# A change to a kernel

A Trainium2 kernel in raw Bass. Each change is traced through the code before it is run; then its result is given, and at the end why.

## The inputs

From the reference program:

~~~python
D_MODEL = 1024
BATCH = 1
SEQ = 256
DEPTH = 1
ATTN_GROUPS = ((128, 1), (512, 4), (2048, 16))
N_ATTN_GROUPS = len(ATTN_GROUPS)
ATTN_HEADS = 8
ATTN_HEAD_DIM = D_MODEL // 16
ATTN_GROUP_WIDTH = ATTN_HEADS * ATTN_HEAD_DIM
ATTN_QKV_WIDTH = N_ATTN_GROUPS * ATTN_GROUP_WIDTH
RET_HEADS = 4
RET_KEY_DIM = D_MODEL // 8
RET_VALUE_DIM = 2 * RET_KEY_DIM
RET_QK_WIDTH = RET_HEADS * RET_KEY_DIM
RET_V_WIDTH = RET_HEADS * RET_VALUE_DIM
RET_CHUNK = 128
N_BRANCHES = 2
IN_SPLITS = (ATTN_QKV_WIDTH, ATTN_QKV_WIDTH, ATTN_QKV_WIDTH,
             RET_QK_WIDTH, RET_QK_WIDTH, RET_V_WIDTH, RET_V_WIDTH,
             D_MODEL, D_MODEL)
IN_WIDTH = sum(IN_SPLITS)
N_EXPERT_GROUPS = 4
EXPERTS_PER_GROUP = 8
N_EXPERTS = N_EXPERT_GROUPS * EXPERTS_PER_GROUP
TOP_K_IN_GROUP = 2
EXPERT_FF = D_MODEL // 2
EPS = 1e-6
kernel_name = "hybrid_dilated_attn_retention_hmoe_block"
_drawn_inputs = setup_inputs
def setup_inputs(seed: int = 0) -> dict:
    key = jax.random.key(seed)
    ks = jax.random.split(key, 16)
    f32 = jnp.float32
    nrm = lambda k, shape, fan_in: jax.random.normal(k, shape, f32) * (fan_in ** -0.5)
    gain = lambda k, shape: 1.0 + 0.01 * jax.random.normal(k, shape, f32)
    return {
        "x": jax.random.normal(ks[0], (BATCH, SEQ, D_MODEL), f32),
        "g_mix": gain(ks[1], (DEPTH, D_MODEL)),
        "w_in": nrm(ks[2], (DEPTH, D_MODEL, IN_WIDTH), D_MODEL),
        "w_attn_branch": nrm(ks[3], (DEPTH, ATTN_GROUP_WIDTH, D_MODEL), ATTN_GROUP_WIDTH),
        "w_ret_branch": nrm(ks[4], (DEPTH, RET_V_WIDTH, D_MODEL), RET_V_WIDTH),
        "w_out": nrm(ks[5], (DEPTH, D_MODEL, D_MODEL), D_MODEL),
        "g_ffn": gain(ks[6], (DEPTH, D_MODEL)),
        "w_group_router": nrm(ks[7], (DEPTH, D_MODEL, N_EXPERT_GROUPS), D_MODEL),
        "b_group_router": 0.01 * jax.random.normal(ks[8], (DEPTH, N_EXPERT_GROUPS), f32),
        "w_expert_router": nrm(ks[9], (DEPTH, D_MODEL, N_EXPERTS), D_MODEL),
        "b_expert_router": 0.01 * jax.random.normal(ks[10], (DEPTH, N_EXPERTS), f32),
        "w_gate": nrm(ks[11], (DEPTH, N_EXPERTS, D_MODEL, EXPERT_FF), D_MODEL),
        "w_up": nrm(ks[12], (DEPTH, N_EXPERTS, D_MODEL, EXPERT_FF), D_MODEL),
        "w_down": nrm(ks[13], (DEPTH, N_EXPERTS, EXPERT_FF, D_MODEL), EXPERT_FF),
        "g_final": gain(ks[14], (D_MODEL,)),
    }
def setup_inputs(seed=0):
    import zlib
    import numpy as np
    out = dict(_drawn_inputs(seed))
    spreads = {}
    factors = {'b_group_router': 3.907, 'b_expert_router': 8.0, 'g_final': 33.124, 'g_ffn': 3.133}
    for name, (base, spread) in spreads.items():
        noise = np.random.default_rng([zlib.crc32(name.encode()), seed]).standard_normal(out[name].shape)
        drawn = base * np.exp(spread * noise) if base else spread * noise
        out[name] = __import__('jax').numpy.asarray(drawn.astype(out[name].dtype))
    for name, factor in factors.items():
        out[name] = (out[name] * factor).astype(out[name].dtype)
    return out
~~~

## The kernel

This version passes the check below. Parts that the changes do not touch are left out, as marked.

~~~python
from contextlib import ExitStack
import numpy as np
import concourse.bass as bass
from concourse import mybir
ALU = mybir.AluOpType
ACT = mybir.ActivationFunctionType
AX_X = mybir.AxisListType.X
F32 = mybir.dt.float32
F32R = mybir.dt.float32r
I32 = mybir.dt.int32
U32 = mybir.dt.uint32
BF16 = mybir.dt.bfloat16
P = 128
# ... lines 14 to 21 left out
TEAM = 4
MASKED = -1e30
def chain(eng, sem, base):
    count = [0]
    def link(ins):
        count[0] += 1
        ins.then_inc(sem, 1)
        eng.wait_ge(sem, base + count[0])
    return link, count
def hybrid_block(nc, x, g_mix, w_in, w_attn, w_ret, w_out, g_ffn, w_router, b_router,
                 w_gate, w_up, w_down, g_final, out):
    T, D = x.shape
    TT = T // P
    KT = D // P
# ... lines 36 to 39 left out
    E, _, FF = w_gate.shape
    FT = FF // P
    NP = E // TEAM
    PAIRS = HEADS // 2
    NR = N_GROUPS + E
    ROUNDS = T // SLOTS
    PASSES = ROUNDS * NP
    CH = 4
    HALF = D // 2
# ... lines 49 to 56 left out
    COL_GR = COL_GA + D
# ... lines 58 to 61 left out
    wg_v = w_gate.rearrange("e (p k) f -> e p (k f)", k=KT)
    wu_v = w_up.rearrange("e (p k) f -> e p (k f)", k=KT)
    wd_v = w_down.rearrange("e (p c) d -> e p (c d)", p=P)
    attn_v = [w_in_v[:, :, c:c + NG * AW].rearrange("p k (g n) -> p k g n", g=NG) for c in (COL_Q, COL_K, COL_V)]
    qk_v = w_in_v[:, :, COL_RQ:COL_RV].rearrange("p k (h n) -> p k h n", h=2)
    gates_v = w_in_v[:, :, COL_GA:COL_GA + 2 * D].rearrange("p k (h n) -> p k h n", h=2)
    x_v = x.rearrange("(a p) d -> p a d", p=P)
    out_v = out.rearrange("(a p) d -> p a d", p=P)
    with ExitStack() as ctx:
        def sb(name, shape, dt=F32):
            return ctx.enter_context(nc.sbuf_tensor(name, shape, dt))
        def sem(name):
            return ctx.enter_context(nc.semaphore(name))
        ps = ctx.enter_context(nc.psum_tensor("ps", [P, 8, 512], F32))
        RAW = 1024
        ring_at = -(-nc.sbuf_base // 32) * 32
        ring = sb("ring", [P, 6, 4096])
        split = nc.alloc_sbuf_tensor_at("split", [P, CH, 2, RAW], F32R, offset=ring_at + 4096 * 4)
        low_part = nc.alloc_sbuf_tensor_at("low_part", [P, CH, RAW], F32R, offset=ring_at)
        high_part = nc.alloc_sbuf_tensor_at("high_part", [P, CH, RAW], F32R, offset=ring_at + 4096 * 4)
        store_at = -(-nc.sbuf_base // 32) * 32
        store = sb("store", [P, 4096])
        xs = store[:, 0:TT * D].rearrange("p (a d) -> p a d", a=TT)
        oAT = nc.alloc_sbuf_tensor_at("oAT", [P, 2, PAIRS, T], F32R, offset=store_at + 4 * TT * D)
        hn_at = -(-nc.sbuf_base // 32) * 32
        hn = sb("hn", [P, TT, KT, P])
        merged_hi = nc.alloc_sbuf_tensor_at("merged_hi", [P, KT, T], F32R, offset=hn_at)
        hT_at = -(-nc.sbuf_base // 32) * 32
        hT = sb("hT", [P, 2, KT, T], F32R)
        hT_slot = nc.alloc_sbuf_tensor_at("hT_slot", [P, 4096], F32, offset=hT_at)
        gain = sb("gain", [P, D])
        ident = sb("ident", [P, P])
        before = sb("before", [P, P], BF16)
        ones = sb("ones", [P, P], BF16)
        ident_b = sb("ident_b", [NP, NP], BF16)
# ... lines 97 to 99 left out
        gain_s = sb("gain_s", [P, KT])
        d3_at = -(-nc.sbuf_base // 32) * 32
# ... lines 102 to 104 left out
        d3_home = nc.alloc_sbuf_tensor_at("d3_home", [P, 2 * D], F32, offset=d3_at)
# ... lines 106 to 118 left out
        UC = [NG * T, NG * P]
        work_at = -(-nc.sbuf_base // 32) * 32
        work = sb("work", [P, 4 * (UC[0] + UC[1])])
        def carve(at):
            def take(n):
                at[0] += n
                return work[:, at[0] - n:at[0]]
            return take
        take = carve([0])
        probs = [take(UC[u // 2]) for u in range(4)]
        probsT = [take(UC[u // 2]) for u in range(4)]
        take = carve([0])
        junk = take(D)
        dist_i = take(T).bitcast(I32)
        resid_i = take(T).bitcast(I32)
        resid_f = take(T)
        dist = take(T)
        all_ones = take(P)
        spread = take(T).rearrange("p (a q) -> p a q", a=TT)
        roots = take(T)
        normed = hn[:, :, :, :].rearrange("p a k q -> p (a k q)").rearrange("p (k t) -> p k t", k=KT)
        take = carve([0])
        qkR = take(4 * T).rearrange("p (a t) -> p a t", a=4)
        attR = [take(3 * P) for _j in range(2)]
        vR, swish = (mid[:, a:a + TT * 2 * RV].rearrange("p (a n) -> p a n", a=TT) for a in (0, TT * 2 * RV))
        take = carve([3072])
        oR = take(TT * 2 * RV).rearrange("p (a n) -> p a n", a=TT)
        take = carve([0])
        merged = take(KT * T).rearrange("p (k t) -> p k t", k=KT)
        merged_lo = nc.alloc_sbuf_tensor_at("merged_lo", [P, KT, T], F32R, offset=work_at + 4 * KT * T)
        take = carve([0])
        x2 = take(TT * D).rearrange("p (a d) -> p a d", a=TT)
        h2T = take(KT * T).rearrange("p (k t) -> p k t", k=KT)
        take = carve([0])
# ... lines 153 to 164 stand in the diff
        oRT_at = -(-nc.sbuf_base // 32) * 32
        oRT = sb("oRT", [P, 2, 2 * RET_HEADS, T], F32R)
        oRT_slot = nc.alloc_sbuf_tensor_at("oRT_slot", [P, 4096], F32, offset=oRT_at)
        spare = sb("spare", [P, 4096])
        stats = sb("stats", [P, 2 * TT, 6])
# ... lines 170 to 175 stand in the diff
        ra = sb("ra", [P, TT, NR])
        rb = sb("rb", [P, TT, NR])
        r1 = sb("r1", [P, 12, TT])
        top = sb("top", [P, TT, 8])
        top_at = sb("top_at", [P, TT, 8], U32)
# ... lines 181 to 185 left out
        pos = sb("pos", [P, TT, E])
        fuller = sb("fuller", [NP, 1])
        begun = sb("begun", [NP, ROUNDS])
        rounds = sb("rounds", [NP, 1], BF16)
        sched = sb("sched", [1, 2, NP], I32)
# ... lines 191 to 200 stand in the diff
        s_wr = sem("s_wr")
        s_gk = sem("s_gk")
        s_mix = sem("s_mix")
        dist_done, dil_done, bias_done = sem("dist_done"), sem("dil_done"), sem("bias_done")
        ones_done, spread_done, roots_psum, roots_ev, normed_done = (sem("ones_done"), sem("spread_done"), sem("roots_psum"),
                                                                     sem("roots_ev"), sem("normed_done"))
        wr_ready = sem("wr_ready")
        proj_done, x2_ev = sem("proj_done"), sem("x2_ev")
# ... lines 209 to 215 stand in the diff
        s_out = sem("s_out")
        last_down = {f: sem(f"last_down{f}") for f in (1, 2)}
        last_down_h = [sem(f"last_down_h{h}") for h in range(2)]
        stream_half, sq_half, ms_half = sem("stream_half"), sem("sq_half"), sem("ms_half")
        const_ready = sem("const_ready")
# ... lines 221 to 247 left out
        b_hi, b_ready = sem("b_hi"), sem("b_ready")
        logits_done, gexp, e2exp = sem("logits_done"), sem("gexp"), sem("e2exp")
        d_route = sem("d_route")
        weighted = sem("weighted")
# ... lines 252 to 260 stand in the diff
        down_done = [sem(f"down_done{h}") for h in range(2)]
        yS_ev = [sem(f"yS_ev{h}") for h in range(2)]
        stream_done = sem("stream_done")
        weighed = [sem(f"weighed{t}") for t in range(TT)]
        fin = [sem(f"fin{t}") for t in range(TT)]
        GI = D // 256
# ... lines 267 to 273 left out
        W_A, W_R, W_G, W_B = 2 * NG * P, 4 * RV, 2 * 512, D
        def raw(s, n):
            return ring[:, 0, s * RAW:s * RAW + n]
        def parts(s, n, steps, in_place=False):
            both = (high_part[:, s, 0:n], low_part[:, s, 0:n]) if in_place else (split[:, s, 0, 0:n], split[:, s, 1, 0:n])
            return [one.rearrange("p (k n) -> p k n", k=steps) for one in both]
        def is_in_place(Q):
            return isinstance(Q, int) and Q >= Q_GATE
# ... lines 282 to 289 stand in the diff
            return ps[:, b, 0:n]
        def banks(b, n=1024):
            return ps[:, b:b + 2, :].rearrange("p b n -> p (b n)")[:, 0:n]
        def s_cols(u):
            return (banks(4, UC[0]), banks(2, UC[0]), bank(6, UC[1]), bank(7, UC[1]))[u]
        block = ctx.enter_context(nc.Block())
        @block.sync
        def _(sp):
# ... lines 298 to 310 left out
            def columns_of(view, n_parts, width, i):
                def piece(s, m):
                    dst = raw(s, 2 * n_parts * width).rearrange("p (k g n) -> p k g n", k=2, g=n_parts)
                    return dst[:, m], view[:, 2 * s + m, :, bass.ds(i * width, width)]
                return piece
            def plain_columns(col, width, i):
                def piece(s, m):
                    dst = raw(s, 2 * width).rearrange("p (k n) -> p k n", k=2)
                    return dst[:, m], w_in_v[:, 2 * s + m, bass.ds(col + i * width, width)]
                return piece
            def full_rows(view, c):
                def piece(s, m):
                    return raw(s, D)[:, m * HALF:(m + 1) * HALF], view[:, c + s, m * HALF:(m + 1) * HALF]
                return piece
            def quarter(slot, src, i):
                sp.dma_start(slots[slot][:, bass.ds(i * 1024, 1024)], src).then_inc(early, 16)
            def load_pair(i):
                load_quad(3 * i, columns_of(attn_v[0], NG, P, i))
                quarter(3, wg_v[0][:, bass.ds(i * 1024, 1024)], i)
                load_quad(3 * i + 1, columns_of(attn_v[1], NG, P, i))
                quarter(4, wg_v[1][:, bass.ds(i * 1024, 1024)], i)
                load_quad(3 * i + 2, columns_of(attn_v[2], NG, P, i))
                quarter(5, wg_v[2][:, bass.ds(i * 1024, 1024)], i)
                quarter(10, wg_v[3][:, bass.ds(i * 1024, 1024)], i)
# ... lines 335 to 342 left out
            sp.sem_inc(gate_loaded, 64)
            def first_home(f):
                row = slice(f * D, (f + 1) * D)
                sp.dma_start(d3_home[:, row], wd_v[3][:, row]).then_inc(early, 16)
            def expert(view, p, j):
                e = TEAM * p + j
                return view[e] if isinstance(e, int) else view[bass.ds(e, 1)].rearrange("e p n -> (e p) n")
            def load_whole(p, view, at, js, loaded):
                for j in js:
                    sp.dma_start(slots[at[j]], expert(view, p, j)).then_inc(loaded, 16)
# ... lines 353 to 356 left out
            quarter(U_AT[3], wu_v[3][:, bass.ds(0, 1024)], 0)
            with sp.Fori(1, GI) as i:
                load_quad(Q_GATE + i, columns_of(gates_v, 2, 256, i), after_use=True)
                quarter(U_AT[3], wu_v[3][:, bass.ds(i * 1024, 1024)], i)
            first_home(1)
            load_quad(Q_ATTN, full_rows(wattn_v, 0), after_use=True)
            load_quad(Q_WRET, full_rows(wret_v, 0), after_use=True, fill=(D_AT[1], wd_v[1], (0, None, 1, None)))
            quarter(D_AT[0], wd_v[0][:, bass.ds(2048, 1024)], 2)
            load_quad(Q_WRET + 1, full_rows(wret_v, CH), after_use=True, fill=(D_AT[1], wd_v[1], (2, None, 3, None)))
            quarter(D_AT[0], wd_v[0][:, bass.ds(3072, 1024)], 3)
            sp.wait_ge(bA_ev, KT // 2)
# ... lines 368 to 387 stand in the diff
                sp.wait_ge(chunk_used, CH * (Q_OUT + 1) + s + 1)
                words = slice(s * RAW, (s + 1) * RAW)
                for j in (1, 2):
# ... lines 391 to 431 stand in the diff
                for j in range(TEAM):
                    last_piece(j, 3 * D + h * HALF, HALF, last_down_h[h])
            for t in range(TT):
                for h in range(2):
                    sp.wait_ge(fin[t], h + 1)
                    cols = slice(h * HALF, (h + 1) * HALF)
# ... lines 438 to 440 left out
        def _(pool):
# ... lines 442 to 469 left out
            pool.affine_select(out=ident_b[:, :], in_=ident_b[:, :], compare_op=ALU.not_equal, fill=1.0, base=0,
                               pattern=[[-1, NP]], channel_multiplier=1).then_inc(const_ready, 1)
            pool.wait_ge(const_ready, 2)
            inv_root(0)
            for g, (window, _dil) in enumerate(GROUPS):
# ... lines 475 to 492 left out
        def _(act):
# ... lines 494 to 510 left out
            act.activation(roots, bank(4, T), ACT.Copy).then_inc(roots_ev, 1)
# ... lines 512 to 515 left out
            def attention(i, n_next):
# ... lines 517 to 534 left out
                at = slice(i, i + 1) if isinstance(i, int) else bass.ds(i, 1)
                act.activation(oAT[:, 0, at, :].rearrange("p a t -> p (a t)"), bank(4, T), ACT.Copy).then_inc(aoT_hi, 1)
# ... lines 537 to 547 left out
            for i in range(TWOS):
# ... lines 549 to 556 left out
                else:
                    act.dma_start(gain_k[:, :], g_ffn.rearrange("(k p) -> p k", p=P),
                                  allow_slow_non_contiguous=True).then_inc(s_gk, 16)
                    act.dma_start(gain_s[:, :], g_ffn.rearrange("(p k) -> p k", k=KT)).then_inc(s_gk, 16)
# ... lines 561 to 608 left out
            def one_pass(n):
                act.wait_ge(gate_done, n + 1)
                act.activation(sg, bank(2), ACT.Silu).then_inc(silu_done, 1)
                act.wait_ge(hidT_done, n + 1)
                act.activation(hidT.rearrange("p f s -> p (f s)"), bank(0), ACT.Copy).then_inc(hidT_ev, 1)
                for h in range(2):
                    act.wait_ge(down_done[h], n + 1)
                    act.activation(yS[:, h * HALF:(h + 1) * HALF], bank(2 + h), ACT.Copy).then_inc(yS_ev[h], 1)
# ... lines 617 to 641 left out
        def _(dve):
# ... lines 643 to 659 left out
            for g in range(1, NG):
                link(dve.tensor_single_scalar(resid_i, dist_i, GROUPS[g][1] - 1, ALU.bitwise_and))
                link(dve.tensor_copy(resid_f, resid_i))
                dve.scalar_tensor_tensor(bias_t[:, g, :], resid_f, MASKED, dist, ALU.mult, ALU.add).then_inc(dil_done, 1)
                dve.wait_ge(dil_done, g)
            for t in range(TT):
                dve.wait_ge(sq_done, t + 1)
                dve.tensor_scalar(ms[:, 0, t:t + 1], ss[:, 0, t:t + 1], 1.0 / D, EPS, ALU.mult, ALU.add).then_inc(ms_done, 1)
                dve.wait_ge(rstd_done, t + 1)
                dve.tensor_scalar(spread[:, t, :], ident[:, :], rstd[:, 0, t:t + 1], None, ALU.mult).then_inc(spread_done, 1)
# ... lines 670 to 672 left out
            def norm_columns(m):
                dve.wait_ge(hT_psum, 3 if m < 2 else 4)
                for k in (2 * m, 2 * m + 1):
                    dve.scalar_tensor_tensor(normed[:, k, :], ps[:, k // 2, (k % 2) * T:(k % 2 + 1) * T], mix_k[:, k:k + 1],
                                             roots, ALU.mult, ALU.mult).then_inc(normed_done, 1)
# ... lines 678 to 693 left out
            def attention(i, n_next):
# ... lines 695 to 701 left out
                def normalise(u):
# ... lines 703 to 705 left out
                    dve.tensor_scalar(probs[u], probs[u], rden[:, u:u + 1], None, ALU.mult).then_inc(ap_norm, 1)
                for u in range(4):
                    span = T if u < 2 else P
                    dve.wait_ge(as_done, 4 * i + u + 1)
                    dve.scalar_tensor_tensor(probs[u].rearrange("p (g s) -> p g s", g=NG),
                                             bias_t[:, :, T - span:T], slope[:, u % 2:u % 2 + 1],
                                             s_cols(u).rearrange("p (g s) -> p g s", g=NG),
                                             ALU.mult, ALU.add).then_inc(as_chain, 1)
# ... lines 714 to 719 left out
                dve.tensor_scalar(slope[:, :], slope[:, :], 2.0 ** (-16.0 / HEADS), None, ALU.mult).then_inc(slope_chain, 1)
# ... lines 721 to 728 left out
                at = slice(i, i + 1) if isinstance(i, int) else bass.ds(i, 1)
# ... lines 730 to 742 left out
            for i in range(TWOS):
# ... lines 744 to 780 left out
                dve.tensor_tensor(oR, oR, swish, ALU.mult).then_inc(r_out, 1)
                low(Q_RET + 3 + 3 * i, 3, n_next)
            for q in range(GI):
                for s in range(CH):
                    low(Q_GATE + 1 + q, s, W_G if q < GI - 1 else W_B)
                if q == 0:
# ... lines 787 to 789 left out
                    dve.tensor_tensor(wr[:, :, :], wr[:, :, :], gain_k[:, :].unsqueeze(2).to_broadcast([P, KT, NR]),
                                      ALU.mult).then_inc(wr_ready, 1)
# ... lines 792 to 794 left out
            for b in range(KT // 2):
# ... lines 796 to 799 left out
                dve.tensor_tensor(merged[:, 2 * b:2 * b + 2, :], ps[:, 4 + b, :].rearrange("p (c t) -> p c t", c=2),
                                  gateA[:, 2 * b:2 * b + 2, :], ALU.mult).then_inc(bA_ev, 1)
# ... lines 802 to 804 left out
            def weigh_branch(u):
# ... lines 806 to 811 left out
                dve.tensor_tensor(gateR[:, tiles, :], ps[:, 0:KT // 2, :].rearrange("p b (c t) -> p (b c) t", c=2)[:, tiles, :],
                                  gateR[:, tiles, :], ALU.mult).then_inc(b_tmp, 1)
            def add_branch(u):
                tiles = slice(*MERGED[u])
                dve.wait_ge(b_tmp, u + 1)
                dve.tensor_tensor(merged[:, tiles, :], merged[:, tiles, :], gateR[:, tiles, :], ALU.add).then_inc(b_sum, 1)
            def merged_low(u):
                tiles = slice(*MERGED[u])
# ... lines 820 to 844 left out
            for t in range(TT):
                for h in range(2):
# ... lines 847 to 850 left out
                    cols = slice(h * HALF, (h + 1) * HALF)
                    dve.tensor_tensor(x2[:, t, cols], bank(4 + 2 * t + h), xs[:, t, cols], ALU.add).then_inc(x2_ev, 1)
# ... lines 853 to 856 left out
            for t in range(TT):
                dve.wait_ge(sq_done, TT + t + 1)
                dve.tensor_scalar(ms[:, 1, t:t + 1], ss[:, 1, t:t + 1], 1.0 / D, EPS, ALU.mult,
                                  ALU.add).then_inc(ms_done, 1)
            dve.wait_ge(rstd_done, 2 * TT)
            dve.wait_ge(logits_done, 1)
            dve.wait_ge(const_ready, 9)
            def per_row(k, n):
                return r1[:, k, :].unsqueeze(2).to_broadcast([P, TT, n])
            lp = ps[:, 0, 0:TT * 64].rearrange("p (a n) -> p a n", a=TT)[:, :, 0:NR]
            dve.scalar_tensor_tensor(lg[:, 0, :], lp[:, 0, :], rstd[:, 1, 0:1], br[:, :], ALU.mult, ALU.add)
            link(dve.scalar_tensor_tensor(lg[:, 1, :], lp[:, 1, :], rstd[:, 1, 1:2], br[:, :], ALU.mult, ALU.add))
            gl, el = lg[:, :, 0:N_GROUPS], lg[:, :, N_GROUPS:NR]
            rga, rgb = ra[:, :, 0:N_GROUPS], rb[:, :, 0:N_GROUPS]
            ids = rev_ids[:, 0:N_GROUPS].unsqueeze(1).to_broadcast([P, TT, N_GROUPS])
            link(dve.tensor_reduce(r1[:, 0, :], gl, AX_X, ALU.max))
            link(dve.tensor_tensor(rgb, gl, per_row(0, N_GROUPS), ALU.is_equal))
            link(dve.tensor_tensor(rgb, rgb, ids, ALU.mult))
            link(dve.tensor_reduce(r1[:, 1, :], rgb, AX_X, ALU.max))
            link(dve.tensor_tensor(rgb, rgb, per_row(1, N_GROUPS), ALU.not_equal))
            for t in range(TT):
                el_g = lg[:, t, N_GROUPS:NR].rearrange("p (g n) -> p g n", g=N_GROUPS)
                ins = dve.scalar_tensor_tensor(el_g, rgb[:, t, :].unsqueeze(2).to_broadcast([P, N_GROUPS, PER_GROUP]), MASKED,
                                               el_g, ALU.mult, ALU.add)
# ... lines 881 to 885 left out
            for place, oh in ((0, oh1), (1, oh2)):
                ins = dve.tensor_tensor(oh[:, :, :], expert_ids[:, :].unsqueeze(1).to_broadcast([P, TT, E]),
                                        top_at[:, :, place:place + 1].to_broadcast([P, TT, E]), ALU.is_equal)
# ... lines 889 to 896 left out
            dve.scalar_tensor_tensor(pos[:, :, :], pp, 1.0, sel[:, :, :], ALU.add, ALU.mult).then_inc(weighted, 1)
            dve.wait_ge(weighted, 1)
            def each(table, t, p):
                return table[:, t, bass.ds(TEAM * p, TEAM)].unsqueeze(2).to_broadcast([P, TEAM, SLOTS])
            def place_tokens(p, at):
                for t in range(TT):
                    dve.tensor_tensor(onehot[:, t, :].rearrange("p (j s) -> p j s", j=TEAM),
                                      slot_ids[:, bass.ds(at, SLOTS)].unsqueeze(1).to_broadcast([P, TEAM, SLOTS]),
                                      each(pos, t, p), ALU.is_equal).then_inc(P_built, 1)
            def weigh_tokens(p, n):
                dve.wait_ge(P_built, TT * n + TT)
                for t in range(TT):
# ... lines 909 to 917 stand in the diff
            def finish_pass(n):
                dve.wait_ge(silu_done, n + 1)
                dve.wait_ge(up_done, n + 1)
                dve.tensor_tensor(hid, sg, bank(3), ALU.mult).then_inc(hid_ready, 1)
                dve.wait_ge(pgt_done, n + 1)
                dve.tensor_copy(gatedT[:, :], bank(1, T)).then_inc(pgt_ev, 1)
            place_tokens(0, 0)
            dve.wait_ge(cnt_done, 1)
            link(dve.tensor_reduce(fuller[:, :], ps[0:NP, 2, 0:TEAM], AX_X, ALU.max))
            dve.tensor_scalar(first_team[:, :], fuller[0:1, :], float(SLOTS), None, ALU.is_le).then_inc(first_ready, 1)
            dve.wait_ge(first_ready, 1)
            link(dve.tensor_scalar(fuller[:, :], fuller[:, :], 1.0, None, ALU.max))
# ... lines 930 to 948 stand in the diff
            dve.scalar_tensor_tensor(last_pass[:, :], ps[0:1, 3, NP - 1:NP], -1.0, sched[:, 1, NP - 1:NP],
                                     ALU.add, ALU.add).then_inc(sched_ready, 1)
            begins = sched[:, 1, :].unsqueeze(1).to_broadcast([1, PASSES, NP])
            order_link, _n = chain(dve, order_chain, 0)
            order_link(dve.tensor_tensor(started, slot_ids[0:1, 0:PASSES].unsqueeze(2).to_broadcast([1, PASSES, NP]),
                                         begins, ALU.is_gt))
            order_link(dve.tensor_reduce(order_f, started, AX_X, ALU.add))
            dve.tensor_scalar(order[:, 0, :], order_f, -1.0, None, ALU.add).then_inc(order_ready, 1)
            order_link(dve.tensor_tensor(started, started, begins, ALU.mult))
# ... lines 958 to 966 stand in the diff
                place_tokens(p, at)
                weigh_tokens(p, n)
                evict_gather(n)
                finish_pass(n)
            def weigh(h, t):
                cols = slice(h * HALF, (h + 1) * HALF)
                dve.tensor_tensor(res[:, t, cols], bank(4 + 2 * t + h), gain[:, cols], ALU.mult).then_inc(weighed[t], 1)
            dve.wait_ge(s_gain, 16)
            for t in range(TT):
                dve.wait_ge(sq_half, t + 1)
                weigh(0, t)
                dve.tensor_scalar(ms[:, 3, t:t + 1], ss[:, 3, t:t + 1], 1.0 / D, EPS, ALU.mult, ALU.add).then_inc(ms_half, 1)
            for t in range(TT):
                dve.wait_ge(ms_half, t + 1)
                dve.wait_ge(sq_done, 2 * TT + t + 1)
                dve.scalar_tensor_tensor(ms[:, 2, t:t + 1], ss[:, 2, t:t + 1], 1.0 / D, ms[:, 3, t:t + 1],
                                         ALU.mult, ALU.add).then_inc(ms_done, 1)
                weigh(1, t)
            dve.wait_ge(rstd_done, 2 * TT + 2)
            for h in range(2):
                cols = slice(h * HALF, (h + 1) * HALF)
                dve.wait_ge(weighed[1], h + 1)
                dve.tensor_scalar(res[:, 1, cols], res[:, 1, cols], rstd[:, 2, 1:2], None, ALU.mult).then_inc(fin[1], 1)
        @block.tensor
        def _(pe):
            def mm(o, l, r, start, stop, shared=False):
                return pe.matmul(o, lhsT=l, rhs=r, start=start, stop=stop, skip_group_check=shared)
            def mm3(o, l, r, start):
                mm(o, l[0], r[0], start, False, True)
                mm(o, l[0], r[1], False, False, True)
                return mm(o, l[1], r[0], False, False, True)
            def unread(n):
                for _i in range(n):
                    mm(ps[:, 7, 0:P], ident[:, :], ident[:, :], True, True)
            def transpose_rows(t):
                pe.wait_ge(s_x[t], 16)
                rows_t = xs[:, t, :].rearrange("q (p k) -> q k p", k=KT)
                for k in range(KT):
                    at = (k % 2) * T + t * P
                    ins = pe.transpose(ps[:, k // 2, at:at + P], rows_t[:, k, :], ident[:, :])
                    if k in (3, 7):
                        ins.then_inc(hT_psum, 1)
            def quad(Q, n, steps, use, chunks=range(CH), in_place=False):
                for s in chunks:
                    pe.wait_ge(lo_ready, CH * Q + s + 1)
                    ins = use(s, parts(s, n, steps, in_place))
# ... lines 1013 to 1038 left out
            for t in range(TT):
                pe.wait_ge(spread_done, t + 1)
                ins = mm(ps[:, 4, t * P:(t + 1) * P], all_ones, spread[:, t, :], True, True)
# ... lines 1042 to 1045 left out
            with pe.Fori(0, PAIRS) as i:
# ... lines 1047 to 1052 left out
                values = rows([bank(0, NG * P), bank(1, NG * P)], True)
# ... lines 1054 to 1057 left out
                for t in (1, 0):
                    span = (t + 1) * P
                    for g in range(NG):
                        for j in range(2):
                            dims = slice(j * HEAD_DIM, (j + 1) * HEAD_DIM)
                            ins = mm(s_cols(2 * (1 - t) + j)[:, g * span:(g + 1) * span], qT[dims, g, t * P:(t + 1) * P],
# ... lines 1064 to 1098 left out
            for i in range(TWOS):
# ... lines 1100 to 1102 left out
                quad(Q_RET + 1 + 3 * i, W_R, 2, rows([bank(2), bank(3)], True))
                pe.wait_ge(rqk_ev, i + 1)
                for j in range(2):
                    mm(ps[:, j, 0:T], qkR[:, 2 + j, 0:P], qkR[:, j, :], True, True)
                    mm(ps[:, j, T:T + P], qkR[:, 2 + j, P:T], qkR[:, j, P:T], True, True).then_inc(rat_done, 1)
                swish_gate = rows([bank(6), bank(7)], True)
# ... lines 1109 to 1111 left out
                for j in range(2):
                    v0, v1 = (vR[:, t, j * RV:(j + 1) * RV] for t in range(TT))
                    mm(ps[:, 2 + j, 0:RV], attR[j][:, 0:P], v0, True, True)
                    mm(ps[:, 2 + j, RV:2 * RV], attR[j][:, P:2 * P], v0, True, False)
                    mm(ps[:, 2 + j, RV:2 * RV], attR[j][:, 2 * P:3 * P], v1, False, True).then_inc(ry_done, 1)
# ... lines 1117 to 1124 left out
            def branch(outs_from, c0, tile_of, oT, n_c, done):
                def use(s, w):
                    c = c0 + s
                    for j in range(KT):
# ... lines 1129 to 1131 left out
                        if c == n_c - 1 and j % 2 == 1 and j < KT - 1:
                            ins.then_inc(done, 1)
# ... lines 1134 to 1143 left out
            def project_out(j0):
                def use(s, w):
                    j = j0 + s
                    pe.wait_ge(b_ready, sum(a <= j for a, _e in MERGED))
                    for t in range(TT):
                        for h in range(2):
                            tokens = slice(t * P, (t + 1) * P)
# ... lines 1151 to 1158 left out
            for t in range(TT):
                for h in range(2):
                    pe.wait_ge(x2_ev, 2 * t + h + 1)
                    for k in range(4):
                        at = h * HALF + k * P
                        ins = pe.transpose(ps[:, 2 * t + h, k * P:(k + 1) * P], x2[:, t, at:at + P], ident[:, :])
                    ins.then_inc(hT_psum, 1)
            pe.wait_ge(wr_ready, 1)
            for t in range(TT):
                pe.wait_ge(hT_dve, 2 * TT + t + 1)
                pe.wait_ge(hT_act, 2 * TT + t + 1)
                for k in range(KT):
                    ins = mm(ps[:, 0, t * 64:t * 64 + NR], h2T[:, k, t * P:(t + 1) * P], wr[:, k, :], k == 0, k == KT - 1)
            ins.then_inc(logits_done, 1)
            def begin_sum(t, h):
                mm(ps[:, 4 + 2 * t + h, :], ident[:, :], x2[:, t, h * HALF:(h + 1) * HALF], True, False, True)
# ... lines 1175 to 1179 left out
            mm(ps[:, 1, 0:E], before[:, :], sel[:, 0, :], True, True)
            mm(ps[:, 1, E:2 * E], ones[:, :], sel[:, 0, :], True, False)
            mm(ps[:, 1, E:2 * E], before[:, :], sel[:, 1, :], False, True).then_inc(pos_done, 1)
            pe.wait_ge(sel_ready, 2)
            chosen = sel_all[:, :].rearrange("p (n j) -> p j n", j=TEAM)
            for j in range(TEAM):
                ins = mm(ps[0:NP, 2, j:j + 1], chosen[:, j, :], ones[:, 0:1], True, True)
            ins.then_inc(cnt_done, 1)
            def scatter(h, t):
                return mm(ps[:, 4 + 2 * t + h, :], gatedT[:, t * P:(t + 1) * P], yS[:, h * HALF:(h + 1) * HALF],
                          False, False, True)
            def team(b, w, steps, left, cols, n_steps):
                for k in steps:
                    for j in range(TEAM):
                        rows_j = slice(j * SLOTS, (j + 1) * SLOTS)
                        ins = mm(ps[rows_j, b, :], left[:, k, rows_j], w[j][k][:, cols], k == 0, k == n_steps - 1)
                return ins
# ... lines 1197 to 1247 stand in the diff
                ins.then_inc(pgt_done, 1)
                pe.wait_ge(hid_ready, n + 1)
                for f in range(FT):
                    ins = pe.transpose(ps[:, 0, f * P:(f + 1) * P], hid[:, f:FF:FT], ident[:, :])
# ... lines 1252 to 1261 stand in the diff
                        if last and f == FT - 1:
                            if h == 1:
                                pe.wait_ge(pgt_ev, n + 1)
# ... lines 1265 to 1271 stand in the diff
            one_pass(0, first=True)
            n_last = final_pass(pe)
            with pe.Fori(1, n_last) as n:
                one_pass(n)
            one_pass(n_last, last=True)
            scatter(0, 1).then_inc(stream_half, 1)
            pe.wait_ge(yS_ev[1], n_last + 1)
            for t in range(TT):
                scatter(1, t).then_inc(stream_done, 1)
_OUT = (1, 256, 1024)
def kernel(x, g_mix, w_in, w_attn_branch, w_ret_branch, w_out, g_ffn, w_group_router, b_group_router,
           w_expert_router, b_expert_router, w_gate, w_up, w_down, g_final):
# ... lines 1284 to 1286 left out
    given = {
# ... lines 1288 to 1296 left out
        "w_gate": np.asarray(w_gate)[0],
        "w_up": np.asarray(w_up)[0],
        "w_down": np.asarray(w_down)[0],
# ... lines 1300 to 1308 left out
~~~

## The check

Each version is built for the chip and then run in the instruction-level simulator with its race detector on. The run must end, and the outputs must be finite and agree with the reference within bounds. A version can fail by a data race, a semaphore race, a deadlock, NaN or inf, wrong values, a read of memory that it has not written, or a refusal by the build. The simulator fills memory that was never written with NaN and refuses most reads of bytes that still belong to an earlier tile.

## Change 1, to the kernel above

~~~diff
--- before.py
+++ after.py
@@ -153,12 +153,13 @@
         xg = take(KT * P).rearrange("p (k s) -> p k s", k=KT)
         sg = take(FF)
         hid = take(FF)
-        hidT = take(FT * P).rearrange("p (f s) -> p f s", f=FT)
-        take = carve([D + KT * T])
-        yS = take(D)
-        take = carve([2 * D + FF])
         onehot = take(TT * P).rearrange("p (a s) -> p a s", a=TT)
         gated = take(TT * P).rearrange("p (a s) -> p a s", a=TT)
+        d3_tail = take(2 * D)
+        take = carve([0])
+        hidT = take(FT * P).rearrange("p (f s) -> p f s", f=FT)
+        take = carve([KT * P])
+        yS = take(D)
         negmax = sb("negmax", [P, 4])
         den = sb("den", [P, 4])
         rden = sb("rden", [P, 4])
@@ -170,6 +171,7 @@
         meanvar = sb("meanvar", [P, 2 * TT, 2])
         rstdR = sb("rstdR", [P, 2 * TT])
         gap = sb("gap", [P, 2])
+        wr_at = -(-nc.sbuf_base // 32) * 32
         wr = sb("wr", [P, KT, NR])
         br = sb("br", [P, NR])
         lg = sb("lg", [P, TT, NR])
@@ -191,10 +193,10 @@
         order = sb("order", [1, 2, PASSES], I32)
         last_pass = sb("last_pass", [1, 1], I32)
         first_team = sb("first_team", [1, 1], I32)
-        started = work[0:1, 3072:3072 + PASSES * NP].rearrange("p (n q) -> p n q", q=NP)
-        order_f = work[0:1, 3584:3584 + PASSES]
-        begin_f = work[0:1, 3648:3648 + PASSES]
         gatedT = sb("gatedT", [P, T])
+        started = nc.alloc_sbuf_tensor_at("started", [1, PASSES, NP], F32, offset=wr_at)[:, :, :]
+        order_f = gatedT[0:1, 0:PASSES]
+        begin_f = gatedT[0:1, PASSES:2 * PASSES]
         res = hn[:, :, :, :].rearrange("p a k q -> p a (k q)")
         s_x = [sem(f"s_x{t}") for t in range(TT)]
         s_gain = sem("s_gain")
@@ -209,7 +211,7 @@
         raw_loaded = [sem(f"raw_loaded{s}") for s in range(CH)]
         hi_ready, lo_ready, chunk_used = sem("hi_ready"), sem("lo_ready"), sem("chunk_used")
         gate_loaded, up_loaded = sem("gate_loaded"), sem("up_loaded")
-        down_loaded, down3_loaded = sem("down_loaded"), sem("down3_loaded")
+        down_loaded = sem("down_loaded")
         early = sem("early")
         order_chain, order_ready = sem("order_chain"), sem("order_ready")
         first_ready = sem("first_ready")
@@ -252,9 +254,9 @@
         sel_ready, pos_done, sched_ready = sem("sel_ready"), sem("pos_done"), sem("sched_ready")
         cnt_done, rounds_ready, sched_psum = sem("cnt_done"), sem("rounds_ready"), sem("sched_psum")
         P_built, Pg_built = sem("P_built"), sem("Pg_built")
-        gather_lo, gather_hi = sem("gather_lo"), sem("gather_hi")
+        gather_part, gather_done = sem("gather_part"), sem("gather_done")
         xg_ev = sem("xg_ev")
-        gate_part, up_half = sem("gate_part"), sem("up_half")
+        gate_part = sem("gate_part")
         gate_done, up_done, silu_done, hid_ready = sem("gate_done"), sem("up_done"), sem("silu_done"), sem("hid_ready")
         hidT_done, hidT_ev = sem("hidT_done"), sem("hidT_ev")
         pgt_done, pgt_ev = sem("pgt_done"), sem("pgt_ev")
@@ -282,8 +284,7 @@
         slots = [ring[:, s, :] for s in range(6)] + [oRT_slot[:, :], mid[:, :], store[:, :], hT_slot[:, :],
                                                          spare[:, :]]
         MERGED = ((0, 1), (1, 2), (2, 4), (4, 6), (6, 8))
-        G_AT, U_AT, D_AT, D3_GUEST = (3, 4, 5, 10), (7, 0, 1, 2), (8, 9, 6), 0
-        D_LAST = (8, 9, 6, 3)
+        G_AT, U_AT, D_AT = (3, 4, 5, 10), (7, 0, 1, 2), (8, 9, 6)
         def final_pass(eng):
             return eng.value_load(last_pass[0:1, 0:1], min_val=NP - 1, max_val=PASSES - 1)
         def bank(b, n=512):
@@ -368,20 +369,15 @@
             load_quad(Q_OUT, full_rows(wout_v, 0), after_use=True, fill=(U_AT[0], wu_v[0], (None, 0, None, 1)))
             load_quad(Q_OUT + 1, full_rows(wout_v, CH), after_use=True, fill=(D_AT[2], wd_v[2], (0, 1, 2, 3)))
             sp.sem_inc(down_loaded, 48)
-            def load_home(p):
+            def load_tail(p):
+                sp.dma_start(d3_tail, expert(wd_v, p, 3)[:, 2 * D:4 * D]).then_inc(down_loaded, 16)
+            def load_ups_downs(p, done):
+                sp.wait_ge(up_done, done)
+                load_whole(p, wu_v, U_AT, range(TEAM), up_loaded)
+                sp.wait_ge(down_done[1], done)
+                load_whole(p, wd_v, D_AT, (0, 1, 2), down_loaded)
                 sp.dma_start(d3_home[:, :], expert(wd_v, p, 3)[:, 0:2 * D]).then_inc(down_loaded, 16)
-            def load_guest(p, done):
-                sp.wait_ge(up_half, done)
-                sp.dma_start(slots[D3_GUEST][:, 0:2 * D], expert(wd_v, p, 3)[:, 2 * D:4 * D]).then_inc(down3_loaded, 16)
-            def load_up_part(p, h):
-                words = slice(h * 2048, (h + 1) * 2048)
-                sp.dma_start(slots[U_AT[1]][:, words], expert(wu_v, p, 1)[:, words]).then_inc(up_loaded, 16)
-            def load_ups(p, done):
-                sp.wait_ge(up_done, done)
-                load_whole(p, wu_v, U_AT, (0, 2, 3), up_loaded)
-                load_up_part(p, 1)
-                sp.wait_ge(down_done[1], done)
-                load_up_part(p, 0)
+                load_tail(p)
             sp.wait_ge(b_ready, len(MERGED))
             sp.dma_start(slots[U_AT[0]][:, 2048:4096], wu_v[0][:, 2048:4096]).then_inc(up_loaded, 16)
             for s in range(CH):
@@ -391,41 +387,40 @@
                     sp.dma_start(slots[U_AT[j]][:, words], wu_v[j][:, words]).then_inc(up_loaded, 16)
             sp.wait_ge(x2_ev, 2 * TT)
             sp.dma_start(slots[D_AT[0]][:, 0:2048], wd_v[0][:, 0:2048]).then_inc(down_loaded, 16)
-            def refill(p, q, n, first=False):
-                if first:
-                    for k, end, done, count in ((0, 2, gate_part, 1), (2, 4, gate_part, 2), (4, KT, gate_done, 1)):
-                        sp.wait_ge(done, count)
-                        for j in range(TEAM):
-                            words = slice(k * FF, end * FF)
-                            sp.dma_start(slots[G_AT[j]][:, words], expert(wg_v, q, j)[:, words]).then_inc(gate_loaded, 16)
-                else:
-                    sp.wait_ge(gate_done, n + 1)
-                    load_whole(q, wg_v, G_AT, range(TEAM), gate_loaded)
-                load_guest(p, n + 1)
-                load_ups(q, n + 1)
-                load_home(q)
-                load_whole(q, wd_v, D_AT, (0, 1, 2), down_loaded)
+            sp.wait_ge(logits_done, 1)
+            load_tail(0)
             sp.wait_ge(first_ready, 1)
-            refill(0, sp.value_load(first_team[0:1, 0:1], min_val=0, max_val=1), 0, first=True)
+            q = sp.value_load(first_team[0:1, 0:1], min_val=0, max_val=1)
+            for k, end, done, count in ((0, 2, gate_part, 1), (2, 4, gate_part, 2), (4, KT, gate_done, 1)):
+                sp.wait_ge(done, count)
+                for j in range(TEAM):
+                    words = slice(k * FF, end * FF)
+                    sp.dma_start(slots[G_AT[j]][:, words], expert(wg_v, q, j)[:, words]).then_inc(gate_loaded, 16)
+            load_ups_downs(q, 1)
             sp.wait_ge(sched_ready, 2)
             sp.wait_ge(order_ready, 1)
             def team_of(n):
                 return sp.value_load(order[0:1, 0, bass.ds(n, 1)], min_val=0, max_val=NP - 1)
             n_last = final_pass(sp)
             with sp.Fori(1, n_last - 1) as n:
-                refill(team_of(n), team_of(n + 1), n)
+                p = team_of(n + 1)
+                sp.wait_ge(gate_done, n + 1)
+                load_whole(p, wg_v, G_AT, range(TEAM), gate_loaded)
+                load_ups_downs(p, n + 1)
             q = NP - 1
             sp.wait_ge(gate_done, n_last)
             load_whole(q, wg_v, G_AT, range(TEAM), gate_loaded)
-            load_guest(team_of(n_last - 1), n_last)
-            load_ups(q, n_last)
+            sp.wait_ge(up_done, n_last)
+            load_whole(q, wu_v, U_AT, range(TEAM), up_loaded)
+            sp.wait_ge(down_done[1], n_last)
             def last_piece(j, at, n_words, loaded):
-                words = slice(at, at + n_words)
-                sp.dma_start(slots[D_LAST[j]][:, words], expert(wd_v, q, j)[:, words]).then_inc(loaded, 16)
-            for j in range(3):
+                if j < 3:
+                    to = slots[D_AT[j]][:, at:at + n_words]
+                else:
+                    to = d3_home[:, at:at + n_words] if at < 2 * D else d3_tail[:, at - 2 * D:at - 2 * D + n_words]
+                sp.dma_start(to, expert(wd_v, q, j)[:, at:at + n_words]).then_inc(loaded, 16)
+            for j in range(TEAM):
                 last_piece(j, 0, 2 * D, last_down[1])
-            sp.wait_ge(gate_done, n_last + 1)
-            last_piece(3, 0, 2 * D, last_down[1])
             for j in range(TEAM):
                 last_piece(j, 2 * D, D, last_down[2])
             for h in range(2):
@@ -909,9 +904,14 @@
                     dve.tensor_tensor(gated[:, t, :].rearrange("p (j s) -> p j s", j=TEAM),
                                       onehot[:, t, :].rearrange("p (j s) -> p j s", j=TEAM), each(gate, t, p),
                                       ALU.mult).then_inc(Pg_built, 1)
+            def evict_part(u):
+                dve.wait_ge(gather_part, u + 1)
+                steps = slice(2 * u, 2 * u + 2)
+                dve.tensor_tensor(xg[:, steps, :], bank(u % 2, 2 * P).rearrange("p (k s) -> p k s", k=2),
+                                  gain_s[:, steps].unsqueeze(2).to_broadcast([P, 2, P]), ALU.mult).then_inc(xg_ev, 1)
             def evict_gather(n):
-                for h, done in enumerate((gather_lo, gather_hi)):
-                    dve.wait_ge(done, n + 1)
+                for h in range(2):
+                    dve.wait_ge(gather_done, 2 * n - 1 + h)
                     steps = slice(4 * h, 4 * h + 4)
                     dve.tensor_tensor(xg[:, steps, :], bank(h).rearrange("p (k s) -> p k s", k=4),
                                       gain_s[:, steps].unsqueeze(2).to_broadcast([P, 4, P]), ALU.mult).then_inc(xg_ev, 1)
@@ -930,19 +930,22 @@
             link(dve.tensor_scalar(begun[:, :], slot_ids[0:NP, 0:ROUNDS * SLOTS:SLOTS], fuller[:, 0:1], None, ALU.is_le))
             link(dve.tensor_reduce(fuller[:, :], begun[:, :], AX_X, ALU.add))
             dve.tensor_copy(rounds[:, :], fuller[:, :]).then_inc(rounds_ready, 1)
+            evict_part(0)
             dve.wait_ge(gexp, TT)
             dve.wait_ge(e2exp, 1)
             link(dve.tensor_scalar(r1[:, 9, :], r1[:, 6, :], 1.0, None, ALU.add))
             link(dve.tensor_tensor(r1[:, 9, :], r1[:, 9, :], r1[:, 2, :], ALU.mult))
             link(dve.reciprocal(r1[:, 10, :], r1[:, 9, :]))
+            evict_part(1)
             dve.tensor_tensor(oh1[:, :, :], oh1[:, :, :], per_row(10, E), ALU.mult).then_inc(weighted, 1)
             link(dve.tensor_tensor(r1[:, 11, :], r1[:, 10, :], r1[:, 6, :], ALU.mult))
             link(dve.tensor_tensor(oh2[:, :, :], oh2[:, :, :], per_row(11, E), ALU.mult))
             dve.wait_ge(weighted, 2)
             dve.tensor_tensor(gate[:, :, :], oh1[:, :, :], oh2[:, :, :], ALU.add).then_inc(weighted, 1)
-            evict_gather(0)
+            evict_part(2)
             dve.wait_ge(weighted, 3)
             weigh_tokens(0, 0)
+            evict_part(3)
             dve.wait_ge(sched_psum, 1)
             dve.tensor_copy(sched[:, :, :].rearrange("p a n -> p (a n)"), ps[0:1, 3, 0:2 * NP]).then_inc(sched_ready, 1)
             dve.wait_ge(sched_ready, 1)
@@ -958,9 +961,9 @@
             order_link(dve.tensor_reduce(begin_f, started, AX_X, ALU.max))
             order_link(dve.scalar_tensor_tensor(begin_f, slot_ids[0:1, 0:PASSES], -1.0, begin_f, ALU.add, ALU.subtract))
             dve.tensor_scalar(order[:, 1, :], begin_f, float(SLOTS), None, ALU.mult).then_inc(order_ready, 1)
-            finish_pass(0)
             dve.wait_ge(order_ready, 2)
             dve.wait_ge(sched_ready, 2)
+            finish_pass(0)
             with dve.Fori(1, final_pass(dve) + 1) as n:
                 p = dve.value_load(order[0:1, 0, bass.ds(n, 1)], min_val=0, max_val=NP - 1)
                 at = dve.value_load(order[0:1, 1, bass.ds(n, 1)], min_val=0, max_val=(ROUNDS - 1) * SLOTS)
@@ -1197,51 +1200,52 @@
             def steps_of(home, n_words, n):
                 return [home[:, k * n_words:(k + 1) * n_words] for k in range(n)]
             w_gate, w_up = ([steps_of(slots[a], FF, KT) for a in at] for at in (G_AT, U_AT))
-            w_down, w_down_last = ([steps_of(slots[a], D, FT) for a in at] for at in (D_AT, D_LAST))
-            w_down.append(steps_of(d3_home, D, 2) + steps_of(slots[D3_GUEST], D, 2))
+            w_down = [steps_of(slots[a], D, FT) for a in D_AT] + [steps_of(d3_home, D, 2) + steps_of(d3_tail, D, 2)]
             def one_pass(n, first=False, last=False):
                 pe.wait_ge(P_built, TT * n + TT)
                 if first:
                     pe.wait_ge(hn_done, TT)
                 else:
                     pe.wait_ge(pgt_ev, n)
-                def gather(steps):
+                def gather(steps, width):
                     for k in steps:
                         for t in range(TT):
-                            ins = mm(ps[:, k // 4, (k % 4) * P:(k % 4 + 1) * P], hn[:, t, k, :], onehot[:, t, :],
+                            ins = mm(ps[:, k // width % 2, k % width * P:(k % width + 1) * P], hn[:, t, k, :], onehot[:, t, :],
                                      t == 0, t == TT - 1)
                     return ins
-                gather(range(4)).then_inc(gather_lo, 1)
+                def gates(steps):
+                    return team(2, w_gate, steps, xg, slice(0, FF), KT)
                 if first:
-                    gather((4, 5))
+                    gather((0, 1), 2).then_inc(gather_part, 1)
+                    gather((2, 3), 2).then_inc(gather_part, 1)
                     pe.wait_ge(early, 16 * (TEAM * PAIRS + GI + 4 + CH + 6))
                     pe.wait_ge(gate_loaded, 64)
-                    pe.wait_ge(xg_ev, 1)
-                    for k in (0, 2):
-                        team(2, w_gate, range(k, k + 2), xg, slice(0, FF), KT).then_inc(gate_part, 1)
-                    gather((6, 7)).then_inc(gather_hi, 1)
+                    for u in range(2):
+                        pe.wait_ge(xg_ev, u + 1)
+                        gates((2 * u, 2 * u + 1)).then_inc(gate_part, 1)
+                        gather((2 * u + 4, 2 * u + 5), 2).then_inc(gather_part, 1)
                     begin_sum(1, 1)
                     pe.wait_ge(rounds_ready, 1)
                     mm(ps[0:1, 3, 0:NP], rounds[:, :], ident_b[:, :], True, True)
                     mm(ps[0:1, 3, NP:2 * NP], rounds[:, :], before[0:NP, 0:NP], True, True).then_inc(sched_psum, 1)
-                    pe.wait_ge(xg_ev, 2)
+                    for u in (2, 3):
+                        pe.wait_ge(xg_ev, u + 1)
+                        ins = gates((2 * u, 2 * u + 1))
+                    ins.then_inc(gate_done, 1)
                 else:
-                    gather(range(4, KT)).then_inc(gather_hi, 1)
-                    pe.wait_ge(yS_ev[0], n)
-                    scatter(0, 0)
-                    pe.wait_ge(xg_ev, 2 * n + 2)
+                    for h in range(2):
+                        gather(range(4 * h, 4 * h + 4), 4).then_inc(gather_done, 1)
+                    for h in range(2):
+                        pe.wait_ge(yS_ev[h], n)
+                        for t in range(TT):
+                            scatter(h, t)
+                    pe.wait_ge(xg_ev, 2 * n + 4)
                     pe.wait_ge(gate_loaded, 64 * n + 192)
-                team(2, w_gate, range(4 if first else 0, KT), xg, slice(0, FF), KT).then_inc(gate_done, 1)
+                    gates(range(KT)).then_inc(gate_done, 1)
                 if first:
                     pe.wait_ge(sched_ready, 2)
-                else:
-                    pe.wait_ge(yS_ev[1], n)
-                    scatter(0, 1)
-                    scatter(1, 0)
-                    scatter(1, 1)
-                pe.wait_ge(up_loaded, 80 * n + 144)
-                for h, done in enumerate((up_half, up_done)):
-                    team(3, w_up, range(4 * h, 4 * h + 4), xg, slice(0, FF), KT).then_inc(done, 1)
+                pe.wait_ge(up_loaded, 64 * n + 144)
+                team(3, w_up, range(KT), xg, slice(0, FF), KT).then_inc(up_done, 1)
                 pe.wait_ge(Pg_built, TT * n + TT)
                 for t in range(TT):
                     ins = pe.transpose(ps[:, 1, t * P:(t + 1) * P], gated[:, t, :], ident[:, :])
@@ -1252,10 +1256,8 @@
                 ins.then_inc(hidT_done, 1)
                 pe.wait_ge(hidT_ev, n + 1)
                 if not last:
-                    pe.wait_ge(down_loaded, 64 * n + 64)
+                    pe.wait_ge(down_loaded, 80 * n + 80)
                 for f in range(FT):
-                    if f == 2 and not last:
-                        pe.wait_ge(down3_loaded, 16 * n + 16)
                     if last and f in (0, 2):
                         pe.wait_ge(last_down[max(f, 1)], 16 * TEAM)
                     for h in range(2):
@@ -1265,7 +1267,7 @@
                                 pe.wait_ge(yS_ev[0], n + 1)
                                 scatter(0, 0).then_inc(stream_half, 1)
                             pe.wait_ge(last_down_h[h], 16 * TEAM)
-                        ins = team(2 + h, w_down_last if last else w_down, range(f, f + 1), hidT,
+                        ins = team(2 + h, w_down, range(f, f + 1), hidT,
                                    slice(h * HALF, (h + 1) * HALF), FT)
                         if f == FT - 1:
                             ins.then_inc(down_done[h], 1)
~~~

### Trace

1. The diff, in order.
   - `work` carve: hidT moves to columns 0..511, yS to 1024..2047, onehot to 2048..2303, gated to 2304..2559. New `d3_tail` is 2560..4607.
   - `wr_at` is recorded. `started` moves onto the bytes from `wr`, and `order_f` and `begin_f` move into `gatedT`.
   - Semaphores: down3_loaded, up_half, gather_lo and gather_hi go. gather_part and gather_done come.
   - D3_GUEST (slot 0) and D_LAST (slot 3) go.
   - SP: `load_tail`, `load_ups_downs`, a new first refill, loop and last pieces.
   - DVE: `evict_part` four times in pass 0, new `gather_done` counts, and `finish_pass(0)` after the order waits.
   - PE: gather width 2 on banks 0/1 in pass 0, scatters before the gates, new load thresholds.

2. Carve sizes. `work` has 4*(768+384) = 4608 columns. xg is 0..1023, sg 1024..1535, hid 1536..2047, then onehot 256, gated 256 and tail 2048, ending exactly at 4608. The carve is in bounds.

3. Does hidT over xg steps 0..3 clobber live data? ACT writes hidT after `hidT_done` n+1. PE issues that transpose after the gate and up matmuls that read xg, and the Trainium skill's TensorE page has matmuls start and complete in program order. DVE writes xg again only after `gather_done`, which PE reaches after the down matmuls that read hidT, and PE had waited `hidT_ev`. Closed both ways.

4. Does yS over sg and hid clobber anything? ACT writes yS half 0 after `down_done[0]`. DVE's read of sg ended at `hid_ready`, and PE read hid in the transposes before `hidT_done`. In the next pass, Silu writes sg after `gate_done` n+1. PE now does all four scatters (`for h ... wait_ge(yS_ev[h], n)`) before `gates(range(KT))`, so yS has been read. hid is written after `up_done`, later still. With the scatters left after the gates this would have raced; the move closes it.

5. In the last pass, scatter(0,0) runs before the h=1 team at f=3, and it reads yS 1024..1535 while hidT at 0..511 is still needed. ACT writes only yS half 0 before this in the printed lines. The final squares on ACT start from `stream_half`, and their output operand is in left-out lines. `junk` names columns 0..1023, so a write there would meet hidT, but no printed line shows that use. It remains an unseen point.

6. x2 as a live buffer in pass 0. x2 is 0..2047. evict_part(0) writes 0..255 after `gather_part` 1, and PE waited `hn_done` TT before that gather. begin_sum(1,1) reads 1536..2047, which is first overwritten by hid after `up_done`, issued later on PE. The other begin_sum calls are in left-out lines before `one_pass`, ahead of every gather. Silu on 1024..1535 waits `gate_done`. Closed by PE order.

7. h2T is 2048..4095. onehot lands on its k=0 and gated on k=1. DVE waited `logits_done` before routing, hence before `place_tokens(0, 0)`. SP waits `logits_done` before `load_tail(0)`. PE's earlier readers of columns up to 4607 (probsT) precede that increment. Closed.

8. `started` is [1,64,8] F32 = 2048 bytes. `wr` is 8*36*4 = 1152 bytes, so the rest covers br (144), lg (288), ra (288) and part of rb; with 32-byte padding rb ends at 2176. Are these dead? wr was read by PE before `logits_done`. br and lg serve routing, and DVE has passed the `gexp` TT and `e2exp` waits. The DVE accesses to ra and rb precede in its strict FIFO. `started` is written whole by the is_gt instruction before any read, and `order_link` waits between the steps. Closed.

9. `order_f` and `begin_f` in gatedT 0..127, partition 0: the next writer is the gatedT copy in `finish_pass(0)`. That now follows `wait_ge(order_ready, 2)`, whose two increments sit on the last readers. PE reads gatedT only after `pgt_ev`. Closed.

10. Pass 0 PSUM. gather(0,1) goes to bank 0 columns 0..255, gather(2,3) to bank 1, gather(4,5) to bank 0 after `xg_ev` 1, and gather(6,7) to bank 1 after `xg_ev` 2. `evict_part(u)` reads bank u%2, 256 columns, after `gather_part` u+1. PE never rewrites a bank under a read. Bank 2 held the counts; DVE reduced them before evict_part(0), and gates wait `xg_ev` 1. Partial gates start at k==0 only, so the bank 2 groups survive the gathers, which clear bits only in banks 0 and 1. Within each gather column, t=0 and t=1 are adjacent. Bank 3 holds the schedule; `sched_ready` 2 precedes the up matmuls.

11. Deadlock in pass 0? DVE: evict 0, evict 1, evict 2 (needs `gather_part` 3, which PE gives after `xg_ev` 1), weigh, evict 3 (needs 4, given after `xg_ev` 2), then `sched_psum`. PE: `rounds_ready` was given before evict 0; `sched_psum` comes before the `xg_ev` 3 wait. DVE raises `sched_ready` 2 and both `order_ready` increments without PE, then finishes. PE waits `sched_ready` 2 and goes on. No cycle.

12. Counts.
    - xg_ev: 4 in pass 0, then 2 each. Pass 1 ends at 6 = 2*1+4, pass 2 at 8.
    - gather_done: pass 1 gives 1, 2 = 2n-1+h; pass 2 gives 3, 4.
    - gate_loaded: 64, then 3*4*16 = 192, giving 256 = 64*1+192; 64 more per pass.
    - up_loaded: 16 + 4*2*16 = 144, then 64 per pass: 208 at n=1.
    - down_loaded: 48+16+16 = 80, then 3+1+1 transfers = 80: 160 at n=1. SP issues the next set only after `down_done[1]`, so no later transfer can fill an earlier wait.

13. SP loads. `load_ups_downs(q, 1)` serves pass 1, trip n=1 serves pass 2, and the last trip n_last-2 serves n_last-1. U slots (7, 0, 1, 2) are rewritten after `up_done`, D slots, home and tail after `down_done[1]`, and G slots after `gate_done` (in the first refill, steps 0 to 3 already after `gate_part` 1 and 2). Slot 0 now has one owner. The value_load of q follows `first_ready`.

14. Last pass. `last_piece(3, 0, 2*D)` fills d3_home; at=2048 gives tail 0..1023; at=3072+512h gives tail 1024+512h. w_down[3] reads home for f 0,1 and tail for f 2,3. Each last_down semaphore gets 4*16 = 64 = 16*TEAM. All follow `down_done[1]` n_last.

15. Later-pass PSUM: gates write bank 2 after `yS_ev[0]`, up writes bank 3 after `yS_ev[1]`; bank 1 is guarded by `pgt_ev` n and bank 0 by `hidT_ev`. Scatters read the old gatedT before `pgt_done` n+1 lets DVE overwrite it. Closed.

16. Weighing: no printed access is unordered, all counts agree, and SBUF does not grow apart from alignment. The riskiest new access is Silu and hid writing over yS, closed by the four scatters preceding the gates on PE. The remaining doubt is the ACT square output in left-out lines. The forecast is that it passes.

Verdict before the run: it passes the check (chance of passing: 80 in 100).

### Result

The version passed the check. It also gave the right result on a Trainium2 chip.

## Why change 1 passed

A near version failed with a data race:

~~~text
RaceCondition: Single-core race (core 0)
WRITE(gatedT) without proper synchronization with prior op READ(gatedT) which is DVE instruction #339, but this WRITE is only synchronized with DVE instructions through #338.
Prior Instruction I-1912 : DVE TensorScalarPtr wait:S[order_chain]>=5 out=[dt.int32@order_set+64:[[128, 1], [1, 64]]] in=[dt.float32@gatedT_set+64:[[256, 1], [1, 64]], 32] op0=AluOpType.mult reverse0=False op1=AluOpType.bypass reverse1=False apply_transpose=False is_tensor_scalar_addr=False is_scalar_tensor_tensor=False is_tensor_tensor_scan=False negate_second_output=False  update:S[order_ready]++1
[cut]
~~~

From that version to this one:

~~~diff
--- before.py
+++ after.py
@@ -962,7 +962,7 @@
             order_link(dve.scalar_tensor_tensor(begin_f, slot_ids[0:1, 0:PASSES], -1.0, begin_f, ALU.add, ALU.subtract))
             dve.tensor_scalar(order[:, 1, :], begin_f, float(SLOTS), None, ALU.mult).then_inc(order_ready, 1)
-            finish_pass(0)
             dve.wait_ge(order_ready, 2)
             dve.wait_ge(sched_ready, 2)
+            finish_pass(0)
             with dve.Fori(1, final_pass(dve) + 1) as n:
                 p = dve.value_load(order[0:1, 0, bass.ds(n, 1)], min_val=0, max_val=NP - 1)
~~~

The change puts `order_f` and `begin_f` into `gatedT[0:1, 0:2 * PASSES]`, and `finish_pass(0)` then writes all of `gatedT` with `dve.tensor_copy(gatedT[:, :], bank(1, T))`. The last reader of `begin_f` is the `order[:, 1, :]` instruction, which raises `order_ready`. Here `dve.wait_ge(order_ready, 2)` stands before `finish_pass(0)`, so both schedule readers have completed.

The near version called `finish_pass(0)` before that wait. Its message names the read: input `gatedT_set+64` with 64 elements, which is `begin_f`, waiting `order_chain>=5` and updating `order_ready`. That is DVE #339. The message names the write only by its buffer; the first write of `gatedT` after that read is the copy in `finish_pass(0)`, and it was synchronized only through #338. The fifth `order_link` covers the instruction before #339. The waits inside `finish_pass` (`silu_done`, `up_done`, `pgt_done`) come from ACT and PE, and the latest DVE signal that the printed PE lines wait for before `pgt_done` is `sched_ready` 2, raised before the order chain.

The rule comes from the message: a DVE write after a DVE read of the same bytes needs a completion wait or an explicit drain; queue order is not counted. The Trainium skill's VectorE page measures stale data for the read-after-write case and states nothing as measured for this write-after-read. The near version on a chip: not run. Before the change `order_f` and `begin_f` lay in `work` columns 3584 and up, so the early `finish_pass(0)` did not touch them.

The trace in hindsight. The forecast was right. Step 9 decided it: it found the reuse of `gatedT` 0..127 and closed it with `wait_ge(order_ready, 2)`, whose two increments sit on the readers of `order_f` and `begin_f`. Step 16 ranked the Silu and hid writes over yS as the riskiest access, while the near version broke at step 9's place. Step 8 rests partly on "precede in its strict FIFO", which the near message shows is too weak a ground for this checker; the later waits in the DVE link chain are the better one. Step 5 and part of step 6 rested on left-out lines, the ACT square outputs and the other `begin_sum` calls; the pass leaves no fault reported there.

To carry over. When scratch values are moved into a buffer that the same VectorE stream later overwrites, check that a wait on the completion of the last scratch reader, not only of its predecessor, or an explicit drain stands before the overwrite. Check this also where both instructions sit on one queue.
